# A change to a kernel

A Trainium2 kernel in raw Bass. Each change is traced through the code before it is run; then its result is given, and at the end why.

## The inputs

From the reference program:

~~~python
D_MODEL = 2048
BATCH = 1
SEQ = 256
DEPTH = 1
GRID_W = 64
CTX_LEN = 256
EPS = 1e-6
CONV_DIM = D_MODEL // 2
CONV_WIDTH = 31
SGU_DIM = D_MODEL // 2
SGU_CHUNK = 128
SGU_GROUPS = SGU_DIM // 128
NA_HEAD_DIM = 64
NA_HEADS = (D_MODEL // 2) // NA_HEAD_DIM
NA_DIM = NA_HEADS * NA_HEAD_DIM
NA_KH = 8
NA_KW = 16
N_BRANCH = 3
D_FF = 4 * D_MODEL
Q_OFF = 2 * CONV_DIM + 2 * SGU_DIM
K_OFF = Q_OFF + NA_DIM
V_OFF = K_OFF + NA_DIM
G_OFF = V_OFF + NA_DIM
IN_DIM = G_OFF + N_BRANCH * D_MODEL
NEG_INF = -1e30
DEPTH_2 = 2
CHUNK = 64
N_META = 16
Q_BLOCK = 128
N_MIXERS = 2
RMS_EPS = 1e-6
DA_HEADS = 8
DA_HEAD_DIM = D_MODEL // (2 * DA_HEADS)
DA_V_DIM = 2 * DA_HEAD_DIM
ROPE_THETA = 500000.0
ROPE_DIM = DA_HEAD_DIM // 4
POOL_WINDOWS = (2, 4, 8, 16)
POOL_GROUPS = len(POOL_WINDOWS)
POOL_GROUP_DIM = D_MODEL // POOL_GROUPS
N_ATTN_LAYERS = (DEPTH_2 + 1) // 2
N_POOL_LAYERS = DEPTH_2 // 2
_drawn_inputs = setup_inputs
def setup_inputs(seed=0):
    out = dict(first_inputs(seed))
    for name, value in second_inputs(seed + 1).items():
        if name != "x":
            out[name + "_2"] = value
    return out
def setup_inputs(seed=0):
    import zlib
    import numpy as np
    out = dict(_drawn_inputs(seed))
    spreads = {}
    factors = {'norm1_g': 2.981,
     'b_in': 7.701,
     'conv_b': 27.21,
     'conv_ln_g': 14.56,
     'conv_ln_b': 64.0,
     'sgu_ln_g': 6.454,
     'sgu_ln_b': 25.197,
     'sgu_b': 3.323,
     'na_rpb': 6.906,
     'b_o': 27.452,
     'b_ff1': 19.225,
     'b_ff2': 26.368,
     'attn_lambda_q1_2': 8.0,
     'norm2_g': 3.82}
    for name, (base, spread) in spreads.items():
        noise = np.random.default_rng([zlib.crc32(name.encode()), seed]).standard_normal(out[name].shape)
        drawn = base * np.exp(spread * noise) if base else spread * noise
        out[name] = jnp.asarray(drawn.astype(out[name].dtype))
    for name, factor in factors.items():
        out[name] = (out[name] * factor).astype(out[name].dtype)
    return out
~~~

## The kernel

This version passes the check below. Parts that the changes do not touch are left out, as marked.

~~~python
from contextlib import ExitStack
import numpy as np
import concourse.bass as bass
from concourse import mybir
F32 = mybir.dt.float32
F32R = mybir.dt.float32r
ALU = mybir.AluOpType
ACT = mybir.ActivationFunctionType
AX = mybir.AxisListType
D = 2048
T = 256
NM = 16
L = T + NM
LP = 288
KU = 8
NRAW = 4
NSPLIT = 5
AHEAD = 3
MOD0 = (0, 4, 1, 5, 2, 6, 3, 7)
WHOLE = (2, 5)
NEARLY, NLEAD = 48, 4
NSTART = 64 + NLEAD
# ... lines 23 to 28 stand in the diff
VECS = [("c", 16), ("cc", 16), ("b_mod", 96), ("n1g", 16), ("n2g", 16), ("b_in", 104), ("conv_b", 8),
        ("cln_g", 8), ("cln_b", 8), ("conv_w", 248), ("sln_g", 8), ("sln_b", 8), ("b_o", 16),
        ("b_ff1", 64), ("b_ff2", 16), ("fin_g", 16), ("pre_g", 32), ("post_g", 32), ("sub_g", 2),
        ("p_scale", 16), ("lam", 4)]
VOFF = {}
_at = 0
for _n, _w in VECS:
    VOFF[_n] = _at
    _at += _w
NVEC = _at
C_ID, C_MASK, C_COS, C_SIN, C_ONE, C_EPS = 0, 128, 192, 192 + L, 192 + 2 * L, 193 + 2 * L
NCONST = 194 + 2 * L
SC, HB, BQ, G1, G1C, G2M, LAMC, SG, PB, FP = 0, 32, 136, 144, 160, 176, 192, 196, 200, 216
SQ = dict(sgv=0, cv=8, n2=16, s=32, on=64, z=80, pin=96, z2=112)
ADD = dict(sgv_m=0, sgv=8, cv_m=16, cv=24, n2=32, s=48, on=80, z=96, pin=111, z2=127)
MEAN = dict(x=0, ctx=1, sgv_m=2, sgv=3, cv_m=4, cv=5, n2=6, s1=7, s2=8, on=9, z=17, pin=18, z2=19)
CHUNKS = {L: (0, 128, L - 128), T: (NM, L - 128)}
MCOL = 288
LAST = (5, 10, 14, 16)
ROW = dict(x=0, ctx=1, sgv_m=2, sgv=3, cv_m=4, cv=5, s1=6, on=7, z=15, z2=16)
SGU_TICKS, PIN_TICKS = 7, 6
def conv_steps(t):
    return t % 2 if 26 <= t < 42 + SGU_TICKS else 2 + t % 2
CONV_TICKS, _n = 0, 0
while _n < 248:
    _n += conv_steps(CONV_TICKS)
    CONV_TICKS += 1
GATES = (72, 88, 56)
class Count:
    def __init__(self, sem):
        self.sem, self.n = sem, 0
    def up(self):
        self.n += 1
        return self.sem, 1
class Bank:
    def __init__(self, ap):
        self.ap, self.free = ap, None
class Ticks:
    def __init__(self):
        self.active = []
    def spawn(self, task):
        self.active.append(task)
        return task
    def tick(self):
        for task in list(self.active):
            if next(task, Ticks) is Ticks:
                self.active.remove(task)
    def finish(self, *tasks):
        for task in tasks:
            while task in self.active:
                self.tick()
def unit_plan():
    plan = []
    def full(name, m, kh=2):
        for h in range(kh):
            plan.append((name, m, h))
    def lead(name, m, h0=0):
        for h in range(2):
            for j in range(4):
                plan.append((name, m + j, h0 + h))
    mod = [("mod", nb, q) for nb in MODS for q in range(8)]
    mod0 = [("mod0" if q in WHOLE else "mods", nb, q) for nb in MOD0 for q in range(8)]
    plan += mod0[:NEARLY]
    for j in range(NLEAD):
        plan.append(("w_in", 40 + j, 0))
        plan += mod0[NEARLY + 8 * j:NEARLY + 8 * j + 8]
    for j in range(NLEAD):
        plan.append(("w_in", 40 + j, 1))
    for m in list(range(40 + NLEAD, 56)) + list(range(32, 40)) + list(range(24, 32)):
        full("w_in", m)
    for m in range(8):
        full("w_in", m)
        full("w_in", 8 + m)
    for m in range(16, 24):
        full("w_in", m)
    for g0, name in ((72, "w_sgu"), (88, "w_na"), (56, "w_conv")):
        for m in range(16):
            full("w_in", g0 + m)
            full(name, m, 1)
    for m in range(16):
        full("w_o", m)
    for c in range(4):
        if c == 0:
            lead("w_ff1", 0)
        for m in range(4 if c == 0 else 0, 16):
            full("w_ff1", 16 * c + m)
        lead("w_ff2", 0, 2 * c)
        for m in range(4, 16):
            plan.append(("w_ff2", m, 2 * c))
            plan.append(("w_ff2", m, 2 * c + 1))
    kv, q, glu, sgu, ff1 = NSTART, *(plan.index(("w_in", m, 0)) for m in (32, 0, 56)), plan.index(("w_ff1", 0, 0))
    out = []
    for i, u in enumerate(plan):
        out.append(u)
        for _ in range(1 + i % 2 if kv <= i < q else i % 3 < 2 if q <= i < glu else
                       i % 2 if sgu <= i < ff1 else i >= ff1 and i % 5 < 3):
            if mod:
                out.append(mod.pop(0))
    assert not mod and out.index(("mod", 19, 7)) < out.index(("w_conv", 14, 0))
    assert out.index(("mod", 15, 7)) < out.index(("w_o", 14, 0))
    plan = out
    for h in range(8):
        for m in (16 + 2 * h, 17 + 2 * h, 2 * h, 2 * h + 1, 32 + 2 * h, 33 + 2 * h, 48 + 2 * h, 49 + 2 * h):
            full("w_ain", m)
    lead("w_aout", 0)
    for m in range(4, 16):
        full("w_aout", m)
    lead("w_pin", 0)
    for m in range(4, 32):
        full("w_pin", m)
    for g in range(4):
        plan += [("w_grp", g, 0), ("w_grp", g, 1)]
    lead("w_pout", 0)
    for m in range(4, 16):
        full("w_pout", m)
    return plan
def early_times(plan, lead):
    places = [i for i in range(NSTART) if plan[i][0] != "mod0"]
    at, n = [], 0
    for i in range(NSTART):
        seen = sum(p <= i for p in places)
        upto = min(len(places), seen + lead)
        at.append(places[n:upto])
        n = max(n, upto)
    return at
def split_times(plan):
    act, dve, later = {FIRST - 1: []}, {FIRST - 1: []}, []
    place, use, done = NSTART, NSTART, set()
    n = sum(name != "mod" for name, _, _ in plan[NSTART:])
    def ahead(j, limit):
        nonlocal place
        while place < len(plan) and place <= limit:
            if plan[place][0] != "mod":
                act[j].append(place)
            later.append(place)
            place += 1
    ahead(FIRST - 1, use + AHEAD)
    dve[FIRST - 1] += later[:AHEAD - 1]
    done.update(later[:AHEAD - 1])
    del later[:AHEAD - 1]
    for j in range(FIRST, FIRST + n):
        act[j], dve[j] = [], []
        while plan[use][0] == "mod":
            use += 1
        near = sum(plan[i][0] == "mod" for i in range(use, min(use + AHEAD + 3, len(plan))))
        dve[j] += later
        later.clear()
        ahead(j, use + AHEAD + min(near, 2))
        done.update(dve[j])
        while use not in done:
            dve[j].append(later[0])
            done.add(later.pop(0))
        use += 1
    return act, dve
def build(nc, ar, out_d):
    ctx = ExitStack()
    with ctx:
        def sem(name):
            return ctx.enter_context(nc.semaphore(name))
        def sb(name, shape, dt=F32, stack=ctx, side="left"):
            return stack.enter_context(nc.sbuf_tensor(name, shape, dt, side=side))
        vec = sb("vec", [128, NVEC])
        cst = sb("cst", [128, NCONST])
# ... lines 192 to 205 stand in the diff
        his = [sb(f"hi{i}", [128, KU, 128], F32R) for i in range(NSPLIT)]
        los = [sb(f"lo{i}", [128, KU, 128], F32R) for i in range(NSPLIT)]
        tmp = [sb(f"tmp{i}", [128, L]) for i in range(7)]
        sqr = [sb(f"sqr{i}", [128, L]) for i in range(2)]
        ssum = sb("ssum", [128, L])
        rows = [sb(f"row{i}", [128, L]) for i in range(2)]
        st4 = [sb(f"st{i}", [128, 4]) for i in range(6)]
# ... lines 213 to 218 stand in the diff
            upon.append(sb(f"upon{i}", [128, 12, T], F32, first, "right"))
        first.close()
        CH, CL = (sb(n, [128, 16, T], F32R, early, "right") for n in ("CH", "CL"))
        mrow = [sb(f"mrow{i}", [4, 512], F32, first, "right") for i in range(2)]
        CS = sb("CS", [128, 192], F32R, first, "right")
        comb = sb("comb", [128, 2], F32, first, "right")
        first.close()
        vf = [sb(f"vf{i}", [128, 512], F32, early, "right") for i in range(2)]
        phase = ExitStack()
        VTok = sb("VTok", [128, 4, 1024], F32, phase)
        extra.append(sb(f"raw{NRAW + 4}", [128, KU * 128], F32, first))
        first.close()
        raws += extra
        early.close()
        Q = sb("Q", [128, 8, T], F32, phase)
        Bt = [sb(f"Bt{i}", [128, 6, 64], F32, phase) for i in range(2)]
        Pt = [sb(f"Pt{i}", [128, 512], F32, phase) for i in range(3)]
        PT = [sb(f"PT{i}", [128, 4, T], F32, phase) for i in range(2)]
        mid = ExitStack()
        NA, SGV = (sb(n, [128, 8, T], F32, mid, "right") for n in ("NA", "SGV"))
        phase.close()
        brs = ExitStack()
        BH, BL = (sb(n, [128, 8, T], F32R, brs) for n in ("BH", "BL"))
        tg = [sb(f"tg{i}", [128, T], F32, brs) for i in range(3)]
        U = sb("U", [128, 8, T + 30], F32, mid, "right")
        CV = sb("CV", [128, 8, T], F32, mid, "right")
        mid.close()
        YH, YL = (sb(n, [128, 16, LP], F32R, ctx, "right") for n in ("YH", "YL"))
        brs.close()
        rown, ssum2 = sb("rown", [128, L]), sb("ssum2", [128, L])
        late = ExitStack()
        SW = sb("SW", [32, 4, L], F32, late)
        VF = [sb(f"VF{i}", [128, 2, L], F32, late) for i in range(2)]
        GS = [sb(f"GS{i}", [128, 2, L], F32, late) for i in range(2)]
        EE = [sb(f"EE{i}", [128, 2, L], F32, late) for i in range(2)]
        AA = sb("AA", [128, 432], F32, late)
        late.close()
        last = ExitStack()
        Z = sb("Z", [128, 16, L], F32, last)
        last.close()
        def dense(t):
            return t[:, :, :].rearrange("p k t -> p (k t)")[:, 0:16 * T].rearrange("p (k t) -> p k t", t=T)
        A1H, A1L, Y1H, Y1L = (dense(t) for t in (AH, AL, YH, YL))
        ctxv = G16[:, :].rearrange("p (k t) -> p k t", k=16)
        squares = [two[j // 3][:, 4 * j % 12:4 * j % 12 + 4, :] for two in (under, upon) for j in range(4)]
        XS = VTok[:, :, :].rearrange("p a (b t) -> p (a b) t", t=T)
        KA = G16[:, :].rearrange("p (m t) -> p m t", m=8)
        macc = [maccs[:, 512 * i:512 * i + 512] for i in range(2)]
        ON = maccs[:, 0:2 * L].rearrange("p (d t) -> p d t", d=2)
        AM = maccs[0:16, 2 * L:3 * L]
        WS = G16[:, 0:1024].rearrange("p (g q) -> p g q", g=8)
        BSr = G16[:, 1024:2048].rearrange("p (g q) -> p g q", g=8)
        VQ = [G16[:, 2048 + 256 * i:2304 + 256 * i].rearrange("p (c q) -> p c q", c=2) for i in range(4)]
        M = G16[:, :].rearrange("p (m t) -> p m t", m=16)
        QK = [G16[:, 4 * L * i:4 * L * i + 4 * L].rearrange("p (j t) -> p j t", j=4) for i in range(2)]
        VK = [G16[:, 2176 + 768 * i:2944 + 768 * i].rearrange("p (j c) -> p j c", j=3) for i in range(2)]
        AT = G16[:, 3712:4096]
        G2 = G16[:, :].rearrange("p (m t) -> p m t", m=16)
        psum = [ctx.enter_context(nc.psum_tensor(f"ps{i}", [128, 512], F32)) for i in range(8)]
        acc, (S0, S1, TB, XB) = psum[0:4], psum[4:8]
        SS = (S0, S1)
        ident = cst[:, C_ID:C_ID + 128]
        one = cst[:, C_ONE:C_ONE + 1]
        eps = cst[:, C_EPS:C_EPS + 1]
        def col(name, i):
            o = VOFF[name] + i
            return vec[:, o:o + 1]
        def cols(name, n, at=0):
            o = VOFF[name] + at
            return vec[:, o:o + n]
        def by_row(ap):
            return ap.rearrange("p (r c) -> p r c", r=4)
        def turned(ap):
            return by_row(ap)[:, :, ::-1]
        def sumv(total, n):
            return total[:, L - n:L] if n == T else total[:, 0:n]
        s_vec, s_cst, s_x, s_meta, s_ctx, s_ws, s_bs, s_out = (
            sem(f"s_{n}") for n in ("vec", "cst", "x", "meta", "ctx", "ws", "bs", "out"))
        s_raw = [sem(f"s_raw{i}") for i in range(NRAW + NEXTRA)]
        s_rpb = [sem(f"s_rpb{i}") for i in range(2)]
        s_dve, s_act = sem("s_dve_chain"), sem("s_act_chain")
        s_hi, s_lo, s_unit, s_mod, s_modt, s_modv = (
            sem(f"s_{n}") for n in ("hi", "lo", "unit", "mod", "modt", "modv"))
        s_sq, s_add, s_mean, s_root, s_row = (sem(f"s_{n}") for n in ("sq", "add", "mean", "root", "row"))
        s_rt, s_rb, s_ah = sem("rt"), sem("rb"), sem("ah")
        s_tanh, s_silu, s_lamp, s_lam, s_lame, s_setup = (
            sem(f"s_{n}") for n in ("tanh", "silu", "lamp", "lam", "lame", "setup"))
        s_m0p, s_m0e, s_m0t, s_m0v, s_mx, s_hx, s_lx, s_cs, s_sqx = (
            sem(f"s_{n}") for n in ("m0p", "m0e", "m0t", "m0v", "mx", "hx", "lx", "cs", "sqx"))
        s_k, s_vf, s_vt, s_vtok, s_q, s_mask, s_qk, s_bias, s_max, s_exp, s_pn, s_ptr, s_pta, s_ptv, s_av, s_na = (
            sem(f"s_{n}") for n in ("k", "vf", "vt", "vtok", "q", "mask", "qk", "bias", "max", "exp", "pn", "ptr",
                                    "pta", "ptv", "av", "na"))
        s_ge, s_gm, s_gt, s_gd, s_sgv, s_xc, s_xn, s_vn = (
            sem(f"s_{n}") for n in ("ge", "gm", "gt", "gd", "sgv", "xc", "xn", "vn"))
        s_ga, s_gb, s_u, s_cv, s_cn, s_ct, s_cy = (sem(f"s_{n}") for n in ("ga", "gb", "u", "cv", "cn", "ct", "cy"))
        s_vnt, s_vq, s_sp, s_sy, s_sx, s_bh, s_bl = (sem(f"s_{n}") for n in ("vnt", "vq", "sp", "sy", "sx", "bh", "bl"))
        s_gate, s_br, s_madd, s_mix, s_yh, s_yl, s_wo, s_h, s_al, s_sh, s_shl = (
            sem(f"s_{n}") for n in ("gate", "br", "madd", "mix", "yh", "yl", "wo", "h", "al", "sh", "shl"))
        s_f1, s_fr, s_fh, s_fl, s_f2, s_fx, s_m1, s_m2, s_m3, s_m4, s_m5, s_l1, s_fin = (
            sem(f"s_{n}") for n in ("f1", "fr", "fh", "fl", "f2", "fx", "m1", "m2", "m3", "m4", "m5", "l1", "fin"))
        s_cp, s_si, s_st, s_sd, s_rope, s_vkt, s_vk, s_dq, s_dm, s_de, s_aa, s_att, s_at, s_amt, s_am = (
            sem(f"s_{n}") for n in ("cp", "si", "st", "sd", "rope", "vkt", "vk", "dq", "dm", "de", "aa", "att", "at",
                                    "amt", "am"))
        s_o, s_on, s_oy, s_ow, s_z, s_p1, s_px, s_ph, s_grp, s_gx, s_gh = (
            sem(f"s_{n}") for n in ("o", "on", "oy", "ow", "z", "p1", "px", "ph", "grp", "gx", "gh"))
        plan = unit_plan()
        act_at, dve_at = split_times(plan)
        act_early, dve_early = early_times(plan, AHEAD), early_times(plan, AHEAD - 1)
        unit_no, place_of, raw_free = {}, [], {}
        n_mod = n_m0p = 0
        raw_at, load_no, before, loads, last = [], [], [], [0] * (NRAW + NEXTRA), {}
        for i, key in enumerate(plan):
            b = i % (NRAW + NEXTRA) if i < NSTART else i % NRAW
            loads[b] += 1
            raw_at.append(b)
            load_no.append(loads[b])
            before.append(last.get(b))
            last[b] = i
            if key[0] == "mod":
                n_mod += 1
                raw_free[i] = (s_mod, n_mod)
            elif key[0] == "mod0":
                n_m0p += 1
                raw_free[i] = (s_m0p, n_m0p)
            else:
                unit_no[key] = len(place_of)
                place_of.append(i)
# ... lines 346 to 354 left out
        def sum_of_square(i):
            for name, at in reversed(SQ.items()):
                if i >= at:
                    return ADD[name] + i - at
# ... lines 359 to 361 left out
        def _(e):
# ... lines 363 to 373 left out
            def bias_in(h):
                for half in range(2):
                    src = bass.AP(rel.tensor, rel.offset + (h * 15 + 5 - half) * 128, [[1, 64], [128, 6], [1, 64]])
# ... lines 377 to 393 left out
            for _ in range(NSTART + NRAW + len(dve_at[FIRST - 1]) - 8):
# ... lines 395 to 417 left out
        def _(e):
# ... lines 419 to 427 left out
            def unit(b, k0, parts, start, stop, ready=None):
# ... lines 429 to 435 left out
                for k in range(KU):
# ... lines 437 to 439 left out
                    for i, (xh, xl, o) in enumerate(parts(k0 + k)):
                        e.matmul(b.ap[:, o], hi[:, k, :], xh, start=start and k + i == 0, stop=False,
                                 skip_group_check=many)
                        e.matmul(b.ap[:, o], hi[:, k, :], xl, start=False, stop=False, skip_group_check=many)
                        if k + i == 0:
                            e.wait_ge(s_lo, j + 1)
                        mm = e.matmul(b.ap[:, o], los[j % NSPLIT][:, k, :], xh, start=False,
                                      stop=stop and k == KU - 1, skip_group_check=many)
                mm.then_inc(s_unit, 1)
                tick()
            def gemm(parts, free, n=2, ready=None):
                nonlocal tile_at
                b = opened(bank[tile_at % 4])
                tile_at += 1
                for i in range(n):
                    unit(b, KU * i, parts, i == 0, i == n - 1, ready)
                b.free = free
            def units_together(bs, k0, parts, start, stop, ready):
                nonlocal unit_at
                j0 = unit_at + 1
                unit_at += len(bs)
                for k in range(KU):
                    ready(k0 + k)
                    (xh, xl, o), = parts(k0 + k)
                    for i, b in enumerate(bs):
                        hi, lo = his[(j0 + i) % NSPLIT], los[(j0 + i) % NSPLIT]
                        if k == 0:
                            e.wait_ge(s_hi, j0 + i + 1)
                        e.matmul(b.ap[:, o], hi[:, k, :], xh, start=start and k == 0, stop=False)
                        e.matmul(b.ap[:, o], hi[:, k, :], xl, start=False, stop=False)
                        if k == 0:
                            e.wait_ge(s_lo, j0 + i + 1)
                        mm = e.matmul(b.ap[:, o], lo[:, k, :], xh, start=False, stop=stop and k == KU - 1)
                        if k == KU - 1:
                            mm.then_inc(s_unit, 1)
                for _ in bs:
                    tick()
            def gemm_lead(parts, frees, ready, out=None, joint=(0, 0)):
                nonlocal tile_at
                bs = [bank[(tile_at + i) % 4] for i in range(4)]
                tile_at += 4
                for i in range(2):
                    if joint[i]:
                        if i == 0:
                            for b in bs[:joint[i]]:
                                opened(b)
                        units_together(bs[:joint[i]], KU * i, parts, i == 0, i == 1, ready)
                    for m, b in enumerate(bs):
                        if m >= joint[i]:
                            if i == 0:
                                opened(b)
                            unit(b, KU * i, parts, i == 0, i == 1, ready)
                        if i == 1:
                            b.free = frees(m)
                            if out is not None:
                                spawn(out(m))
            def mean(key, d, n, total=ssum, last=None):
                opened(xb)
                e.wait_ge(s_add, last)
                e.matmul(XB[:, 0:n], ones[d][:, :], sumv(total, n), start=True, stop=True).then_inc(s_mean, 1)
                xb.free = (s_root, MEAN[key] + 1) if key != "s2" else (s_l1, 1)
            def turned_mean(key, n, last, i):
                opened(xb)
                e.wait_ge(s_add, last)
                for c, t in enumerate(CHUNKS[n]):
                    e.matmul(XB[:, MCOL + c:MCOL + c + 1], ssum[:, t:t + 128], ones[2048][:, 0:1], start=(c == 0),
                             stop=False, skip_group_check=True)
                e.wait_ge(s_sq, i + 1)
                for c, t in enumerate(CHUNKS[n]):
                    t -= L - n
                    mm = e.matmul(XB[:, MCOL + c:MCOL + c + 1], sqr[i % 2][:, max(t, 0):max(t, 0) + 128],
                                  ones[2048][:, 0:1], start=False, stop=True, skip_group_check=True)
                mm.then_inc(s_mean, 1)
            def turned_back(n, times, free):
                e.wait_ge(s_rt, times)
                c1 = 0
                for c, t in enumerate(CHUNKS[n]):
                    c0, c1 = c1, t + 128 - (L - n)
                    mm = e.matmul(XB[:, c0:c1], rt[:, c:c + 1].broadcast_to([128, 128]),
                                  ident[:, 128 - (c1 - c0):128], start=True, stop=True)
                mm.then_inc(s_rb, 1)
                xb.free = free
            e.wait_ge(s_setup, 1)
# ... lines 523 to 529 stand in the diff
                        yield
                    opened(xb)
                    for k in range(16):
                        if k % 4 == 0:
                            e.wait_ge(s_sqx, 4 * c + k // 4 + 1)
                        mm = e.matmul(XB[:, 0:T], ones[2048][:, :], squares[4 * c + k // 4][:, k % 4, :],
                                      start=(k == 0), stop=(k == 15))
                    mm.then_inc(s_mean, 1)
                    xb.free = (s_root, MEAN[key] + 1)
                    yield
            def mod0_turn(r):
                yield
                if r < 7:
                    yield
                opened(xb)
                e.wait_ge(s_cst, 16)
                e.wait_ge(s_m0e, r + 1)
                for j in range(4):
                    mm = e.matmul(XB[:, 2 * j:2 * j + 2], mrow[r % 2][0:4, 128 * j:128 * j + 128], comb[0:4, :],
                                  start=True, stop=True)
                mm.then_inc(s_m0t, 1)
                xb.free = (s_m0v, r + 1)
                yield
            spawn(norms())
            e.wait_ge(s_silu, 1)
            e.wait_ge(s_cs, 1)
            for i in range(NSTART):
                name, nb, q = plan[i]
                if name == "w_in":
                    b = opened(bank[nb - 40])
                    unit(b, 0, both, True, False, lambda k: e.wait_ge(s_lx, 2 * k + 2))
                    tick()
                    continue
                r = MOD0.index(nb)
                b = (s0, s1)[r % 2]
                if q == 0:
                    opened(b)
                if name == "mod0":
                    e.wait_ge(*landed(i))
                    for j in range(2):
                        k = 2 * q + j
                        mm = e.matmul(b.ap[0:2, :], vt[:, SC + 2 * k:SC + 2 * k + 2],
                                      raws[raw_at[i]][:, 512 * j:512 * j + 512], start=False, stop=False,
                                      skip_group_check=True)
                    mm.then_inc(s_m0p, 1)
                else:
                    unit_at += 1
                    u = unit_at
                    for part, ready in ((his, s_hi), (los, s_lo)):
                        w = part[u % NSPLIT][:, :, :].rearrange("p k m -> p (k m)")
                        e.wait_ge(ready, u + 1)
                        for j in range(2):
                            k = 2 * q + j
                            mm = e.matmul(b.ap[:, :], CS[:, 4 * k:4 * k + 128], w[:, 512 * j:512 * j + 512],
                                          start=(q == j == 0 and part is his), stop=(q == 7 and j == 1 and part is los),
                                          skip_group_check=True)
                    mm.then_inc(s_unit, 1)
                if q == 7:
                    b.free = (s_m0e, r + 1)
                    spawn(mod0_turn(r))
                tick()
            finish(*ticks.active)
            def mod_turn(nb):
                yield
                opened(xb)
                n = MODS.index(nb) + 1
                e.wait_ge(s_mod, 8 * n)
                for j in range(4):
                    mm = e.matmul(XB[:, j:j + 1], macc[n % 2][:, 128 * j:128 * j + 128], one, start=True, stop=True)
                mm.then_inc(s_modt, 1)
                xb.free = (s_modv, n)
                yield
            def v_turn(m):
                yield
                opened(tb)
                e.wait_ge(s_vf, m + 1)
                for j in range(4):
                    mm = e.transpose(TB[:, 128 * j:128 * j + 128], vf[m % 2][:, 128 * j:128 * j + 128], ident)
                mm.then_inc(s_vt, 1)
                tb.free = (s_vtok, m + 1)
                yield
            for m in range(16):
                if m < NLEAD:
                    unit(bank[m], KU, both, False, True, (lambda k: e.wait_ge(s_lx, 2 * k + 2)) if m == 0 else None)
                    bank[m].free = (s_k, m + 1)
                    tile_at = m + 1
                else:
                    gemm(both, (s_k, m + 1) if m < 8 else (s_vf, m - 7))
# ... lines 618 to 620 left out
            def attend(u):
                h, qt = u // 2, u % 2
                m, rs = h // 2, slice(64 * (h % 2), 64 * (h % 2) + 64)
# ... lines 624 to 715 left out
            br = lambda k: [(BH[:, k, :], BL[:, k, :], slice(0, T))]
# ... lines 717 to 725 left out
            mixed = lambda k: [(Y1H[:, k, :], Y1L[:, k, :], slice(0, T))]
            for m in range(16):
                gemm(mixed, (s_wo, m + 1), ready=(lambda k: e.wait_ge(s_yl, k + 1)) if m == 0 else None)
            shifted = lambda k: [(AH[:, k, 0:T + 2], AL[:, k, 0:T + 2], slice(0, T + 2))]
# ... lines 730 to 753 left out
            full = lambda k: [(AH[:, k, 0:L], AL[:, k, 0:L], slice(0, L))]
# ... lines 755 to 759 left out
            def diff_head(h):
# ... lines 761 to 797 left out
                for d, b in ((0, s0), (1, s1)):
                    ds = slice(128 * d, 128 * d + 128)
# ... lines 800 to 818 left out
            for h in range(8):
                for i in range(8):
                    gemm(full, (s_cp, 6 * h + i + 1) if i < 6 else (s_si, 2 * h + i - 5),
                         ready=a_ready if h == i == 0 else None)
                    if i == 5:
                        tick()
                        heads.append(h)
            yfull = lambda k: [(YH[:, k, 0:L], YL[:, k, 0:L], slice(0, L))]
# ... lines 827 to 846 left out
            tail = lambda k: [(AH[:, k, NM:L], AL[:, k, NM:L], slice(0, T))]
            for m in range(16):
                gemm(tail, (s_si, 16 + m + 1))
            for g in range(4):
                for mp in range(2):
# ... lines 852 to 855 left out
                    for mi in range(2):
                        b = opened(bank[tile_at % 4])
                        tile_at += 1
                        for k in range(4):
# ... lines 860 to 862 left out
                            e.matmul(b.ap[:, 0:T], hi[:, 4 * mi + k, :], Y1H[:, kt, :], start=(k == 0), stop=False)
                            e.matmul(b.ap[:, 0:T], hi[:, 4 * mi + k, :], Y1L[:, kt, :], start=False, stop=False)
                            if mi == k == 0:
                                e.wait_ge(s_lo, j + 1)
                            mm = e.matmul(b.ap[:, 0:T], lo[:, 4 * mi + k, :], Y1H[:, kt, :], start=False, stop=(k == 3))
# ... lines 868 to 877 left out
        def _(e):
# ... lines 879 to 882 left out
            def first_part(i):
# ... lines 884 to 887 left out
                e.activation(his[u % NSPLIT][:, :, :], raws[raw_at[i]][:, :].rearrange("p (k m) -> p k m", k=KU),
# ... lines 889 to 923 left out
            def norms():
                e.wait_ge(s_cst, 16)
                for key, src, s_in in (("x", H[:, :, NM:L], s_x), ("ctx", ctxv, s_ctx)):
                    e.wait_ge(s_in, 16)
                    for j in range(4):
                        at = MEAN[key] * 4 + j
                        e.activation(squares[at], src[:, 4 * j:4 * j + 4, :], ACT.Square).then_inc(s_sqx, 1)
# ... lines 931 to 947 left out
            def modulate():
                n = 0
                for g in range(4):
# ... lines 951 to 953 left out
                    for k in range(4 * g, 4 * g + 4):
                        for hi in (A1H, CH):
# ... lines 956 to 1137 left out
            def mixed_out(m):
# ... lines 1139 to 1142 left out
                e.activation(Y1H[:, m, :], tmp[m % 3][:, 0:T], ACT.Copy, scale=0.5).then_inc(s_yh, 1)
# ... lines 1144 to 1164 left out
            def wo_out(m):
# ... lines 1166 to 1176 left out
                e.activation(AH[:, m, 0:T], H[:, m, NM:L], ACT.Identity, scale=vt[:, G2M + m:G2M + m + 1])
# ... lines 1178 to 1185 left out
            e.activation(AH[:, :, T:T + 2], shift, ACT.Copy).then_inc(s_shl, 1)
# ... lines 1187 to 1191 left out
            def ff1_out(c, m):
# ... lines 1193 to 1202 left out
                e.activation(Y1H[:, m, :], x[:, 0:T], ACT.Copy).then_inc(s_fh, 1)
                yield
            def ff2_out(m):
# ... lines 1206 to 1216 left out
                e.activation(AH[:, m, NM:L], H[:, m, NM:L], ACT.Identity, scale=vt[:, FP + m:FP + m + 1])
# ... lines 1218 to 1220 left out
            def meta_tokens():
# ... lines 1222 to 1228 left out
                e.activation(AH[:, :, 0:NM], mv, ACT.Copy).then_inc(s_m4, 1)
# ... lines 1230 to 1261 left out
            def diff_head(h):
# ... lines 1263 to 1298 left out
                for d in range(2):
# ... lines 1300 to 1302 left out
                    e.activation(YH[:, 2 * h + d, 0:L], ON[:, d, :], ACT.Copy).then_inc(s_yh, 1)
# ... lines 1304 to 1321 left out
            for h in range(8):
                for i in range(8):
# ... lines 1324 to 1327 left out
                    if i == 5:
                        tick()
                        heads.append(h)
# ... lines 1331 to 1352 left out
            def onto():
                for k in range(16):
# ... lines 1355 to 1357 left out
                    e.activation(AH[:, k, 0:L], H[:, k, :], ACT.Identity,
# ... lines 1359 to 1365 left out
            def pool_out(m):
# ... lines 1367 to 1372 left out
                e.activation(Y1H[:, m, :], tmp[2 + m % 2][:, NM:L], ACT.Copy).then_inc(s_ph, 1)
                yield
            def grp_out(m):
# ... lines 1376 to 1379 left out
                e.activation(A1H[:, m, :], tmp[(4 + m) % 7][:, 0:T], ACT.Copy).then_inc(s_gh, 1)
# ... lines 1381 to 1407 left out
        def _(e):
# ... lines 1409 to 1420 left out
            def second_part(i):
                u = number_at[i]
                e.wait_ge(s_hi, u + 1)
                e.tensor_tensor(los[u % NSPLIT][:, :, :], raws[raw_at[i]][:, :].rearrange("p (k m) -> p k m", k=KU),
                                his[u % NSPLIT][:, :, :].bitcast(F32), ALU.subtract).then_inc(s_lo, 1)
            def second_parts(j):
                nonlocal n_mod
                for i in dve_at[j]:
                    name, nb, q = plan[i]
                    raw = raws[raw_at[i]]
                    if name == "mod":
# ... lines 1432 to 1435 left out
                        if q == 0:
                            if turn > 2:
                                e.wait_ge(s_modt, turn - 2)
                            e.tensor_scalar(m[:, :], raw[:, 0:512], s, None, ALU.mult).then_inc(*own.up())
                        else:
                            e.wait_ge(s_mod, n_mod)
                            e.scalar_tensor_tensor(out=m[:, :], in0=raw[:, 0:512], scalar=s, in1=m[:, :],
                                                   op0=ALU.mult, op1=ALU.add).then_inc(*own.up())
                        done()
                        e.scalar_tensor_tensor(out=m[:, :], in0=raw[:, 512:1024],
# ... lines 1446 to 1517 left out
            def modulate():
                n = n_low = 0
                def low(k):
                    nonlocal n_low
                    for hi, lo in ((A1H, A1L), (CH, CL)):
# ... lines 1523 to 1526 left out
                for g in range(4):
# ... lines 1528 to 1530 left out
                    for o, at in ((G1, 16), (G1C, 112)):
                        i = e.scalar_tensor_tensor(out=vt[:, o + 4 * g:o + 4 * g + 4],
                                                   in0=modv[:, at + 4 * g:at + 4 * g + 4], scalar=1.0,
# ... lines 1534 to 1537 left out
                    for k in range(4 * g, 4 * g + 4):
                        for v, (src, o, at) in enumerate(((XS, G1, 0), (ctxv, G1C, 96))):
                            if n + v > 6:
                                e.wait_ge(s_lx, n + v - 6)
                            e.tensor_scalar(tmp[(n + v) % 7][:, 0:T], src[:, k, :], vt[:, o + k:o + k + 1],
                                            modv[:, at + k:at + k + 1], ALU.mult, ALU.add).then_inc(s_mx, 1)
# ... lines 1544 to 1572 left out
            def attend(u):
                h, qt = u // 2, u % 2
                s, sc, rs = SS[u % 2], st4[u % 6], slice(64 * (h % 2), 64 * (h % 2) + 64)
# ... lines 1576 to 1733 left out
            def branch_out(n, m, name):
# ... lines 1735 to 1754 left out
                e.scalar_tensor_tensor(out=Y1L[:, m, :], in0=x[:, 0:T], scalar=0.5, in1=Y1H[:, m, :].bitcast(F32),
# ... lines 1756 to 1776 left out
            def wo_out(m):
# ... lines 1778 to 1784 left out
                e.scalar_tensor_tensor(out=AL[:, m, 0:T], in0=H[:, m, NM:L], scalar=vt[:, G2M + m:G2M + m + 1],
                                       in1=AH[:, m, 0:T].bitcast(F32), op0=ALU.mult,
# ... lines 1787 to 1796 left out
            e.tensor_tensor(AL[:, :, T:T + 2], shift, AH[:, :, T:T + 2].bitcast(F32), ALU.subtract).then_inc(s_sh, 1)
# ... lines 1798 to 1805 left out
            def ff1_out(c, m):
# ... lines 1807 to 1821 left out
                e.tensor_tensor(Y1L[:, m, :], x[:, 0:T], Y1H[:, m, :].bitcast(F32), ALU.subtract).then_inc(s_fl, 1)
            def ff2_out(c, m):
# ... lines 1824 to 1842 left out
                e.scalar_tensor_tensor(out=AL[:, m, NM:L], in0=H[:, m, NM:L], scalar=vt[:, FP + m:FP + m + 1],
                                       in1=AH[:, m, NM:L].bitcast(F32), op0=ALU.mult,
                                       op1=ALU.subtract).then_inc(s_al, 1)
            def meta_tokens():
# ... lines 1847 to 1855 left out
                e.tensor_tensor(AL[:, :, 0:NM], mv, AH[:, :, 0:NM].bitcast(F32), ALU.subtract).then_inc(s_m5, 1)
# ... lines 1857 to 1898 left out
            def diff_head(h):
# ... lines 1900 to 1912 left out
                at = 0
                for i, (nq, nk) in enumerate(((128, L), (128, 144), (16, 16))):
# ... lines 1915 to 1938 left out
                    e.scalar_tensor_tensor(out=AA[0:nq, at:at + nk], in0=ee[0:nq, 0, 0:nk], scalar=sc[0:nq, 2:3],
                                           in1=ee[0:nq, 1, 0:nk], op0=ALU.mult, op1=ALU.subtract).then_inc(s_aa, 1)
                    at += nk
# ... lines 1942 to 1949 left out
                for d in range(2):
# ... lines 1951 to 1957 left out
                    e.tensor_tensor(YL[:, 2 * h + d, 0:L], ON[:, d, :], YH[:, 2 * h + d, 0:L].bitcast(F32),
# ... lines 1959 to 1996 left out
            for h in range(8):
                for i in range(8):
# ... lines 1999 to 2005 left out
                    if i == 5:
                        tick()
                        heads.append(h)
# ... lines 2009 to 2014 left out
            def scaled(k):
                e.tensor_tensor(Z[:, k, :], Z[:, k, :], XB[:, 0:L], ALU.mult).then_inc(*own.up())
                scaled_at.append(own.n)
            def low(k):
                e.wait_ge(s_ah, k + 1)
                e.scalar_tensor_tensor(out=AL[:, k, 0:L], in0=H[:, k, :], scalar=col("pre_g", 16 + k),
                                       in1=AH[:, k, 0:L].bitcast(F32), op0=ALU.mult, op1=ALU.subtract).then_inc(s_al, 1)
# ... lines 2022 to 2057 left out
            def pool_out(m):
# ... lines 2059 to 2077 left out
                e.tensor_tensor(Y1L[:, m, :], x[:, NM:L], Y1H[:, m, :].bitcast(F32), ALU.subtract).then_inc(s_al, 1)
            def grp_out(m):
# ... lines 2080 to 2093 left out
                e.tensor_tensor(A1L[:, m, :], x[:, 0:T], A1H[:, m, :].bitcast(F32), ALU.subtract).then_inc(s_al, 1)
# ... lines 2095 to 2191 left out
def _units(w):
    k, m = w.shape
    return w.reshape(k // 1024, KU, 128, m // 128, 128).transpose(3, 0, 2, 1, 4).reshape(m // 128, k // 1024, 128, 1024)
# ... lines 2195 to 2258 left out
~~~

## The check

Each version is built for the chip and then run in the instruction-level simulator with its race detector on. The run must end, and the outputs must be finite and agree with the reference within bounds. A version can fail by a data race, a semaphore race, a deadlock, NaN or inf, wrong values, a read of memory that it has not written, or a refusal by the build. The simulator fills memory that was never written with NaN and refuses most reads of bytes that still belong to an earlier tile.

## Change 1, to the kernel above

~~~diff
--- before.py
+++ after.py
@@ -23,6 +23,7 @@
 MODS = (8, 9, 10, 11, 16, 17, 18, 19, 12, 13, 14, 15, 20, 21, 22, 23)
 FIRST = 64 - 8 * len(WHOLE) + NLEAD
 NEXTRA = 5
+SPAN_N, CL_AT, CH_AT = 23808, 15616, 19712
 EPS = 1e-6
 SCALE2 = 128.0 ** -0.5
 NEG = -1e30
@@ -192,14 +193,6 @@
         modv = sb("modv", [128, 128])
         vt = sb("vt", [128, 256])
         H = sb("H", [128, 16, L])
-        over = ExitStack()
-        extra, under, upon = [], [], []
-        for i in range(2):
-            under.append(sb(f"under{i}", [128, 12, T], F32, over))
-            extra.append(sb(f"raw{NRAW + i}", [128, KU * 128], F32, over))
-            sb(f"beside{i}", [128, 16 * (LP - T)], F32, over)
-        over.close()
-        AH, AL = sb("AH", [128, 16, LP], F32R), sb("AL", [128, 16, LP], F32R)
         pad = sb("pad", [128, 16])
         rt, spare = pad[:, 0:4], pad[:, 4:5]
         raws = [sb(f"raw{i}", [128, KU * 128]) for i in range(NRAW)]
@@ -213,6 +206,16 @@
         ones = {n: sb(f"ones{n}", [128, 128]) for n in (2048, 1024, 256)}
         maccs = sb("maccs", [128, 1024])
         G16 = sb("G16", [128, 16 * T])
+        over = ExitStack()
+        extra, under, upon = [], [], []
+        for i in range(2):
+            under.append(sb(f"under{i}", [128, 12, T], F32, over))
+            extra.append(sb(f"raw{NRAW + i}", [128, KU * 128], F32, over))
+            sb(f"beside{i}", [128, 16 * (LP - T)], F32, over)
+        over.close()
+        SPAN = sb("span", [128, SPAN_N], F32R, over)
+        over.close()
+        AH, AL = sb("AH", [128, 16, LP], F32R), sb("AL", [128, 16, LP], F32R)
         early, first = ExitStack(), ExitStack()
         for i in range(2):
             extra.append(sb(f"raw{NRAW + 2 + i}", [128, KU * 128], F32, first, "right"))
@@ -523,7 +526,10 @@
             e.matmul(XB[:, 0:2], ones[2048][:, :], vt[:, LAMC:LAMC + 2], start=True, stop=True).then_inc(s_lamp, 1)
             xb.free = (s_lame, 1)
             lat = lambda k: [(A1H[:, k, :], A1L[:, k, :], slice(0, T))]
-            both = lambda k: [(A1H[:, k, :], A1L[:, k, :], slice(0, T)), (CH[:, k, :], CL[:, k, :], slice(T, 2 * T))]
+            def pair(at, to, k):
+                w = SPAN[:, at + T * k:at + T * k + T]
+                return bass.AP(w.tensor, w.offset, [list(w.ap[0]), [to - at, 2], [1, T]])
+            both = lambda k: [(pair(0, CH_AT, k), pair(16 * LP, CL_AT, k), slice(0, 2 * T))]
             def norms():
                 for c, key in enumerate(("x", "ctx")):
                     for _ in range(6 - 3 * c):
~~~

### Trace

1. The hunks.
- Hunk 1 adds `SPAN_N, CL_AT, CH_AT = 23808, 15616, 19712`.
- Hunks 2 and 3 move `under`, `raw4`, `raw5`, `beside`, `AH`, `AL` from after `H` to after `G16`, and add `SPAN`, `[128, 23808]` F32R, opened and closed just before `AH`.
- Hunk 4 makes `both(k)` return one part: two hand-built patterns on `SPAN`, output `slice(0, 2 * T)`.

2. Left side. Is the order consistent? `over` opens after `G16`, takes 2 × (3072 + 1024 + 512) = 9216 elements and closes. `SPAN` starts at that same address S and closes. `AH` (16 × 288 = 4608 elements) then starts at S, and `AL` at S + 4608 = `16 * LP`. The overlays still cover `AH` and `AL` exactly, and the persistent left total is only reordered. So the left offsets 0 and `16 * LP` in `pair` match.

3. Does `SPAN` fit? It is 23808 × 4 = 95232 bytes. Left elements below S:
- `vec`: NVEC = 683; `cst`: 194 + 544 = 738
- `modv` 128, `vt` 256, `H` 4352, `pad` 16
- `raws` 4096, `his` and `los` 10240
- `tmp` 1904, `sqr` 544, `ssum` 272, `rows` 544, `st4` 24
- `ones` 384, `maccs` 1024, `G16` 4096

The sum is 29301 elements = 117204 bytes. Adding 95232 gives 212436 bytes. The Trainium skill (SBUF — State Buffer) gives about 208 KiB usable. The remainder is 556 bytes, an amount that alignment padding of some forty tensors could take. No right-side tensor is live at that point. `CH` is the first right tensor after `first.close()`, so it takes the top 4096 elements and `CL` the 4096 below. The constants agree: 19712 + 4096 = 23808 and 15616 + 4096 = 19712. `SPAN` is sized to end at the top, so space gives no refusal if the padding is 556 bytes.

4. The patterns by hand.
- `pair(0, CH_AT, 0)`: offset 0, `[19712, 2], [1, 256]`, reading 0..255 and 19712..19967.
- k = 8: 2048..2303 and 21760..22015.
- k = 15: 3840..4095 and 23552..23807, the last element of the row.
- `pair(4608, CL_AT, 15)`: step 11008, reading 8448..8703 and 19456..19711.

`dense` puts `A1H[:, k, :]` at `T * k`, so the addresses match. The same skill page allows later dims as element steps along one partition and notes a failure of the 16-bit step field at 32768; both steps lie below that. Every access stays inside the row of `SPAN`. The moving size is 2 × 256 = 512 columns, one bank. The dtype is F32R as before.

5. PSUM flags. With one part, `i` is always 0. In `unit(b, 0, both, True, False, ...)`, `start=start and k + i == 0` is set on the first matmul only, which now covers columns 0..511. All later ones accumulate. The second half, `unit(bank[m], KU, both, False, True, ...)`, stops at k = 7. Columns 0..255 hold the latent part and 256..511 the context part, the old layout. The definition of `many` is left out.

6. Ordering. The reads of slice k follow `e.wait_ge(s_lx, 2 * k + 2)`: 2 for k = 0, 16 for k = 7, 32 for k = 15. The vector `low(k)` loops over `((A1H, A1L), (CH, CL))`, two per k, so the count covers both halves of a pair; its increment lines are left out. `mm.then_inc(s_unit, 1)` stays on the last matmul of the unit. No wait was removed with the old `both`. Physical ordering is therefore unchanged.

7. Who writes the bytes under the name `span`? `SPAN` appears only at its allocation and in `pair`. The writers are the scalar `modulate`, `for hi in (A1H, CH)`, and the vector `low`, all through `AH`, `AL`, `CH`, `CL`. No instruction writes `span`. The first matmul of `unit(b, 0, both, ...)` for `("w_in", 40, 0)`, plan position 48, reads `span` elements 0..255 and 19712..19967. Those bytes were last written as `AH` and `CH` and belong to those tensors. The simulator refuses such a matmul's read of bytes that belong to another tile. The printed aliases of the old code differ: `under` is written as `squares[at]` before it is read, and `A1H` is a view of `AH` itself. Here the tensor is read without ever being written.

8. Weighing. A build refusal is possible only if the 556 bytes of step 3 do not match the padding or the two-level moving pattern is rejected, and steps 3 and 4 speak against both. Addresses, flags and waits are sound, so races and wrong values are not expected. The read in step 7 happens on every schedule, at the first `w_in` matmul. The forecast is a refused read through `span` of memory held by `AH` and `CH`.

Verdict before the run: it reads memory that it has not written, or goes out of bounds (chance of passing: 14 in 100).

### Result

The version read memory that it had not written, or went out of bounds.

~~~text
RuntimeError: Attempt to read data for sbuf tensor span (id: 55) accessed memory that's potentially conflicting with
  - AH (line 190, 
~~~

## Trying a fix

Step 7 holds: the refused reader is `span` (id: 55), and the owner is `AH` (line 190; the rest is cut). A repair must write and read these bytes under one name. Rebinding `A1H`, `A1L`, `CH`, `CL` once covers every writer and reader, while `AH` keeps its own later rows.

~~~diff
--- before.py
+++ after.py
@@ -262,5 +262,7 @@
         def dense(t):
             return t[:, :, :].rearrange("p k t -> p (k t)")[:, 0:16 * T].rearrange("p (k t) -> p k t", t=T)
-        A1H, A1L, Y1H, Y1L = (dense(t) for t in (AH, AL, YH, YL))
+        A1H, A1L, CH, CL = (SPAN[:, at:at + 16 * T].rearrange("p (k t) -> p k t", t=T)
+                            for at in (0, 16 * LP, CH_AT, CL_AT))
+        Y1H, Y1L = (dense(t) for t in (YH, YL))
         ctxv = G16[:, :].rearrange("p (k t) -> p k t", k=16)
         squares = [two[j // 3][:, 4 * j % 12:4 * j % 12 + 4, :] for two in (under, upon) for j in range(4)]
~~~

The scalar and vector writers now claim the bytes as `span` before `pair` reads them, and `grp_out` writes through the same views. The old `CH` and `CL` allocations still reserve the space. Remaining risks are a left-out line mixing `AH` with `A1H`, an ownership test that spans the gap between the two blocks, and a `span` that ends below the right edge, so that `CL` meets `mrow` or `vf`. These look less likely than a pass. Chance of passing: 77 in 100.

The patched version passed the check.

The run confirms that views of `SPAN` settle the ownership fault and that `pair` runs, though not on a chip. The patch keeps the single pattern and adds no wait. It likely leaves the addresses as they were, and now places `CH` and `CL` by construction. If the addresses are the same, the program does the same work as before and the patch only quiets the check. "every writer and reader" holds for the printed lines and is a guess for those left out. The old right-side allocations only hold space now.

## Why change 1 failed

The deciding rule comes from the message: most reads under one tensor's name of bytes owned by another overlapping tensor are refused, a matmul's among them, whatever the semaphores order.

The earlier kernel also overlaid tensors, but `under` is written as `squares[at]` before it is read, and the old `both` read `A1H` through `AH`, its writer.

On a chip (not run) likely only the checker objects: `e.wait_ge(s_lx, 2 * k + 2)` orders the reads, provided the right-side `CH` and `CL` really lay at those offsets.

The trace in hindsight. Step 7 decided it. The count in step 3 is false: the widths in `VECS` sum to 750, not 683, so the sum is 29368 elements and 117472 + 95232 = 212704 bytes, about 100 below a limit of about 212,800 and not 556. Step 8 repeats the 556 and wrongly makes any mismatch with the padding a cause of refusal: only padding above the remainder would overflow, while smaller padding would leave `CH` above `CH_AT`. The verdict does not rest on it. Plan position 48 holds. Step 3 also rested on a guess about padding; the build accepted `SPAN`, which settles the doubt whether it fits. The patched version keeps `pair`, so the two-level moving pattern of step 4 is accepted. Steps 5 and 6 rested on left-out lines (`many`, the `s_lx` increments).

To carry over. When a change adds a tensor laid over others so that one access pattern can reach several buffers, check that the producers also write through that new tensor; matching addresses and waits do not satisfy the simulator's check of which tensor owns the bytes.
